# A change to a kernel

A Trainium2 kernel in raw Bass. Each change is traced through the code before it is run; then its result is given, and at the end why.

## The inputs

From the reference program:

~~~python
D_MODEL = 1024
BATCH = 1
SEQ = 1024
DEPTH = 1
CHUNK = 64
D_MIX = D_MODEL
SB_HEADS = 8
SB_HEAD_DIM = 64
D_SB = SB_HEADS * SB_HEAD_DIM
CONV_GROUPS = 8
D_CONV = D_MIX - D_SB
CONV_WIDTH = 3
Q_BLOCK = 128
D_IN_PROJ = 3 * D_SB + 3 * D_CONV
PEER_HEADS = 8
N_KEYS = 128
N_EXPERTS = N_KEYS * N_KEYS
D_KEY = 256
D_HALF = D_KEY // 2
TOPK_HALF = 16
TOPK = 16
TOKEN_BLOCK = 128
EPS = 1e-6
kernel_name = "hymba_stickbreak_shortconv_peer_block"
_drawn_inputs = setup_inputs
def setup_inputs(seed: int = 0) -> dict:
    key = jax.random.key(seed)
    ks = jax.random.split(key, 16)
    f32 = jnp.float32
    def gain(k, n):
        return (1.0 + 0.02 * jax.random.normal(k, (DEPTH, n))).astype(f32)
    return {
        "x": jax.random.normal(ks[0], (BATCH, SEQ, D_MODEL), f32),
        "norm1_g": gain(ks[1], D_MODEL),
        "w_in": jax.random.normal(ks[2], (DEPTH, D_MODEL, D_IN_PROJ), f32) * D_MODEL ** -0.5,
        "q_norm_g": gain(ks[3], SB_HEAD_DIM),
        "k_norm_g": gain(ks[4], SB_HEAD_DIM),
        "conv_w": jax.random.normal(ks[5], (DEPTH, CONV_WIDTH, D_CONV), f32) * CONV_WIDTH ** -0.5,
        "sb_out_g": gain(ks[6], D_SB),
        "conv_out_g": gain(ks[7], D_CONV),
        "w_out": jax.random.normal(ks[8], (DEPTH, D_MIX, D_MODEL), f32) * D_MIX ** -0.5,
        "norm2_g": gain(ks[9], D_MODEL),
        "peer_w_q": jax.random.normal(ks[10], (DEPTH, D_MODEL, PEER_HEADS * D_KEY), f32) * D_MODEL ** -0.5,
        "peer_sub_keys": jax.random.normal(ks[11], (DEPTH, 2, N_KEYS, D_HALF), f32) * D_HALF ** -0.5,
        "peer_u": jax.random.normal(ks[12], (DEPTH, N_EXPERTS, D_MODEL), f32) * D_MODEL ** -0.5,
        "peer_v": jax.random.normal(ks[13], (DEPTH, N_EXPERTS, D_MODEL), f32) * 0.5,
    }
def setup_inputs(seed=0):
    import zlib
    import numpy as np
    out = dict(_drawn_inputs(seed))
    spreads = {}
    factors = {'q_norm_g': 11.161,
     'k_norm_g': 15.521,
     'conv_out_g': 2.81,
     'sb_out_g': 5.178,
     'norm2_g': 3.55}
    for name, (base, spread) in spreads.items():
        noise = np.random.default_rng([zlib.crc32(name.encode()), seed]).standard_normal(out[name].shape)
        drawn = base * np.exp(spread * noise) if base else spread * noise
        out[name] = __import__('jax').numpy.asarray(drawn.astype(out[name].dtype))
    for name, factor in factors.items():
        out[name] = (out[name] * factor).astype(out[name].dtype)
    return out
~~~

## The kernel

This version passes the check below. Parts that the changes do not touch are left out, as marked.

~~~python
from contextlib import ExitStack
import concourse.bass as bass
from concourse import mybir
F32 = mybir.dt.float32
BF16 = mybir.dt.bfloat16
U32 = mybir.dt.uint32
I32 = mybir.dt.int32
ALU = mybir.AluOpType
ACT = mybir.ActivationFunctionType
AX_X = mybir.AxisListType.X
P = 128
D = 1024
S = 1024
BLOCKS = S // P
KD = D // P
HEADS = 8
DH = 64
DSB = HEADS * DH
CH = DSB // P
SCALE = DH ** -0.5
PH = 8
TOPK = 16
NKEYS = 128
PICKS = PH * TOPK
GROUP = 4
GROUPS = PICKS // GROUP
U_SLOTS = 8
V_SLOTS = 16
W_SLOTS = 4
PIECES = 48
PIECE_Q, PIECE_K, PIECE_V, PIECE_XC, PIECE_C, PIECE_B, PIECE_OUT, PIECE_PEER = 0, 4, 8, 12, 16, 20, 24, 32
EPS = 1e-6
# ... lines 33 to 40 stand in the diff
        def sb(name, shape, dt=F32):
            return ctx.enter_context(nc.sbuf_tensor(name, shape, dt))
        def ps(name, shape):
            return ctx.enter_context(nc.psum_tensor(name, shape, F32))
        def sem(name):
            return ctx.enter_context(nc.semaphore(name))
# ... lines 47 to 49 left out
        kT = sb("kT", [P, CH, S])
        vals_sb = sb("vals_sb", [P, BLOCKS, DSB])
        x_next = sb("x_next", [P, D])
        x_mix = sb("x_mix", [P, D])
        h_next = sb("h_next", [P, D])
        h_mix = sb("h_mix", [P, D])
        hT = sb("hT", [P, KD, P])
        g2_all = sb("g2_all", [P, D])
        ra = sb("ra", [P, S + 1])
        rb = sb("rb", [P, S])
        rc = sb("rc", [P, S])
        rd = sb("rd", [P, S])
        band = sb("band", [P, S + 7 * P], BF16)
        qT = sb("qT", [P, CH, P])
        uT = sb("uT", [P, CH, P + 2])
        cvT = sb("cvT", [P, CH, P])
        sbT = sb("sbT", [P, CH, P])
        diag = sb("diag", [P, 2, GROUP, P])
        keysT = sb("keysT", [P, 2 * NKEYS])
        ident = sb("ident", [P, P])
        ones = sb("ones", [P, 1])
        chan_sb = sb("chan_sb", [P, C_END])
        iota_i = sb("iota_i", [P, TOPK], I32)
        iota_f = sb("iota_f", [P, TOPK])
        top_v = sb("top_v", [P, 2 * PH, TOPK])
        top_i = sb("top_i", [P, 2 * PH, TOPK], U32)
        sum_v = sb("sum_v", [P, PH, TOPK])
        sum_p = sb("sum_p", [P, PH, TOPK], U32)
        top_f = rd[:, 0:256].rearrange("p (c k) -> p c k", c=2 * PH)
        pos = rd[:, 256:512].bitcast(U32).rearrange("p (i k) -> p i k", i=2)
        pos_f = rd[:, 512:768].rearrange("p (i k) -> p i k", i=2)
        sel = rd[:, 768:1024].rearrange("p (i k) -> p i k", i=2)
        gate_e = sb("gate_e", [P, PH, TOPK])
# ... lines 83 to 89 left out
        ss = sb("ss", [P, 2 * HEADS])
        rs_a = sb("rs_a", [P, 2 * HEADS])
        rs_t = sb("rs_t", [P, 2 * HEADS])
        inv1 = sb("inv1", [P, 1])
        invqk = sb("invqk", [P, 2 * HEADS])
        ss2 = sb("ss2", [P, 2])
        inv2 = sb("inv2", [P, 2])
        invh = sb("invh", [P, 1])
# ... lines 98 to 101 left out
        pz = ps("pz", [P, S])
        pt = ps("pt", [P, 1024])
        pm = ps("pm", [P, 1024])
        po = pm[:, 512:1024]
        consts_in = sem("consts_in")
# ... lines 107 to 112 stand in the diff
        h_ready = sem("h_ready")
        h_turned = sem("h_turned")
        hT_ready = sem("hT_ready")
        qk_sq = sem("qk_sq")
        qk_norm = sem("qk_norm")
        v_kept = sem("v_kept")
# ... lines 119 to 124 stand in the diff
        cv_ss = sem("cv_ss")
        cv_ss_kept = sem("cv_ss_kept")
        z_psum = sem("z_psum")
        z_masked = sem("z_masked")
        beta_ready = sem("beta_ready")
        a_ready = sem("a_ready")
        a_turned = sem("a_turned")
        aT_ready = sem("aT_ready")
        av_done = sem("av_done")
        sb_kept = sem("sb_kept")
        sb_turned = sem("sb_turned")
        sbT_ready = sem("sbT_ready")
        h2_ready = sem("h2_ready")
        h2_turned = sem("h2_turned")
        h2T_ready = sem("h2T_ready")
        pq_ready = sem("pq_ready")
        s_psum = sem("s_psum")
        s_ready = sem("s_ready")
        s_ranked = sem("s_ranked")
        gate_arg = sem("gate_arg")
# ... lines 145 to 149 left out
        x_mix_set = sem("x_mix_set")
# ... lines 151 to 162 left out
        def wait(eng, s, value):
            if not (isinstance(value, int) and value <= 0):
                eng.wait_ge(s, value)
        def apart(eng):
            eng.sem_inc(passed, 1)
        def grid(ap, n):
            return ap.rearrange("p (a b) -> p a b", a=n)
        def spread(ap, n):
            return ap.unsqueeze(2).to_broadcast([ap.shape[0], ap.shape[1], n])
        block = ctx.enter_context(nc.Block())
        @block.sync
        def _(sp):
            sp.dma_start(chan_sb[:], chan).then_inc(consts_in, 16)
# ... lines 176 to 184 stand in the diff
                sp.wait_ge(acc_free, b + 2)
                sp.dma_start(out[bass.ds(b * P, P), :], x_mix[:]).then_inc(y_out, 16)
                sp.wait_ge(y_out, 16 * (b + 1))
                sp.sem_inc(x_mix_free, 1)
            sp.sem_inc(x_mix_free, 1)
# ... lines 190 to 194 left out
            sp.wait_ge(y_out, 16 * BLOCKS)
        @block.gpsimd
        def _(pool):
            nc.gpsimd.memset(ident[:], 0.0).then_inc(consts_set, 1)
            nc.gpsimd.memset(band[:], 0.0).then_inc(consts_set, 1)
            nc.gpsimd.iota(iota_i[:], [[1, TOPK]], base=0, channel_multiplier=0).then_inc(iota_set, 1)
            nc.gpsimd.memset(ones[:], 1.0).then_inc(consts_set, 1)
# ... lines 202 to 213 left out
            def two_rounds(b, m):
                for r in range(2):
                    first = m * 2 * V_SLOTS + r * V_SLOTS
                    nc.gpsimd.tensor_copy(idx_now[:, r, :], idx_mix[:, bass.ds(first, V_SLOTS)]).then_inc(idx_slice, 1)
                    pool.wait_ge(idx_slice, (b * (PICKS // V_SLOTS)) + 2 * m + r + 1)
                    apart(pool)
                    for g in range(V_SLOTS // GROUP):
                        n = b * GROUPS + (2 * m + r) * (V_SLOTS // GROUP) + g
                        wait(pool, dots_done, n + 1 - U_SLOTS // GROUP)
# ... lines 223 to 228 left out
                        wait(pool, group_done, n + 1 - V_SLOTS // GROUP)
# ... lines 230 to 243 left out
                    two_rounds(b, m)
        @block.tensor
        def _(pe):
# ... lines 247 to 360 stand in the diff
                    pe.wait_ge(acc_free, b + 1)
                for j in range(GROUP):
                    k = n * GROUP + j
                    pe.wait_ge(v_in[k % V_SLOTS], 16 * (b * (PICKS // V_SLOTS) + k // V_SLOTS + 1))
                    for half in range(2):
                        mm = nc.tensor.matmul(acc[:, half * 512:(half + 1) * 512], diag[:, n % 2, j, :],
                                              v_ring[:, k % V_SLOTS, half * 512:(half + 1) * 512],
                                              start=(k == 0), stop=(k == PICKS - 1))
# ... lines 369 to 446 stand in the diff
                act.wait_ge(wgt_ready, b * GROUPS + n + 1)
                if n == 0:
                    act.wait_ge(acc_free, b + 1)
                else:
                    wait(act, group_done, b * GROUPS + n - 1)
                for j in range(GROUP):
                    a = nc.scalar.activation(diag[:, n % 2, j, :], ident[:], copy, scale=wgt[:, n % 2, j:j + 1])
                a.then_inc(diag_ready, 1)
            def gelu(b, n):
                act.wait_ge(dots_done, b * GROUPS + n + 1)
                nc.scalar.activation(acts[:, n % 2, :], dots[:, n % 2, :], ACT.Gelu).then_inc(gelu_done, 1)
            def take(b):
                act.wait_ge(picks_ready, b + 1)
                nc.scalar.activation(h_mix[:], h_next[:], copy).then_inc(h_mix_set, 1)
                nc.scalar.activation(gate_mix[:], gate_next[:].rearrange("p h k -> p (h k)"),
                                     copy).then_inc(h_mix_set, 1)
            def take_residual(b):
                act.wait_ge(x_mix_free, b + 1)
# ... lines 465 to 489 stand in the diff
        def _(dve):
            V = nc.vector
            count = {"here": 0, "front": 0}
            def step(ins):
                ins.then_inc(own_v, 1)
                count["here"] += 1
            def settle(b):
                dve.wait_ge(own_v, b * count["front"] + count["here"])
            def inverse_root(b, o, sums, n, scale, done=None):
                a, t = rs_a[:, 0:n], rs_t[:, 0:n]
                step(V.tensor_scalar(a, sums, scale, EPS, ALU.mult, ALU.add))
                settle(b)
                step(V.tensor_scalar(o.bitcast(I32), a.bitcast(I32), 1, None, ALU.logical_shift_right))
                settle(b)
                step(V.tensor_scalar(o.bitcast(I32), o.bitcast(I32), -1.0, MAGIC, ALU.mult, ALU.add))
                settle(b)
                for i in range(4):
                    step(V.tensor_tensor(t, o, o, ALU.mult))
                    settle(b)
                    step(V.scalar_tensor_tensor(t, t, -0.5, a, ALU.mult, ALU.mult))
                    settle(b)
                    last = V.scalar_tensor_tensor(o, t, 1.5, o, ALU.add, ALU.mult)
                    if i == 3 and done is not None:
                        last.then_inc(done, 1)
                    else:
                        step(last)
# ... lines 516 to 535 stand in the diff
                apart(dve)
                row = lambda r, c: r[:, o + c * NKEYS:o + (c + 1) * NKEYS]
                for c in range(4):
                    step(V.max(top_v[:, 4 * q + c, 0:8], row(rb, c)))
# ... lines 540 to 547 left out
                for c in range(4):
                    step(V.max(top_v[:, 4 * q + c, 8:16], row(rc, c)))
                settle(b)
                apart(dve)
                for c in range(4):
# ... lines 553 to 560 stand in the diff
                step(V.tensor_tensor(rc[:].rearrange("p (h i j) -> p h i j", h=4, i=TOPK), first, second, ALU.add))
                settle(b)
                apart(dve)
# ... lines 564 to 574 left out
                for c in range(4):
                    step(V.max(sum_v[:, h0 + c, 8:16], row(ra, c)))
                settle(b)
                apart(dve)
# ... lines 579 to 619 stand in the diff
                    inverse_root(b, invqk[:], ss[:], 2 * HEADS, 1.0 / DH)
                    for i in range(2):
                        V.tensor_tensor(grid(rb[:, i * 512:(i + 1) * 512], HEADS),
# ... lines 623 to 639 stand in the diff
                        settle(b)
                        for c in range(CH):
# ... lines 642 to 690 stand in the diff
                    step(V.reciprocal(rden[:], den[:]))
                    settle(b)
                    wait(dve, h_mix_set, 2 * b)
                    step(V.tensor_tensor(gate_next[:], gate_e[:], spread(rden[:], TOPK), ALU.mult))
                    wait(dve, idx_taken, b)
                    V.scalar_tensor_tensor(idx_next[:], sel[:, 0, :], float(NKEYS), sel[:, 1, :], ALU.mult,
                                           ALU.add).then_inc(picks_ready, 1)
            def weights(b, n):
                dve.wait_ge(gelu_done, b * GROUPS + n + 1)
                V.tensor_tensor(wgt[:, n % 2, :], acts[:, n % 2, :], gate_mix[:, n * GROUP:(n + 1) * GROUP],
                                ALU.mult).then_inc(wgt_ready, 1)
            def dot(b, n):
                for j in range(GROUP):
                    k = n * GROUP + j
                    dve.wait_ge(u_in[k % U_SLOTS], 16 * (b * (PICKS // U_SLOTS) + k // U_SLOTS + 1))
                    u = u_ring[:, k % U_SLOTS, :]
                    d = V.tensor_tensor_reduce(u, u, h_mix[:], 1.0, 0.0, ALU.mult, ALU.add,
                                               dots[:, n % 2, j:j + 1])
                d.then_inc(dots_done, 1)
            def finish(b):
                dve.wait_ge(group_done, (b + 1) * GROUPS)
                dve.wait_ge(x_mix_set, b + 1)
                V.tensor_tensor(x_mix[:], acc[:], x_mix[:], ALU.add).then_inc(acc_free, 1)
# ... lines 714 to 719 left out
            step(V.tensor_copy(iota_f[:], iota_i[:]))
            settle(0)
# ... lines 722 to 739 stand in the diff
            for n in range(GROUPS):
                if n >= 1:
                    weights(BLOCKS - 1, n - 1)
# ... lines 743 to 781 left out
~~~

## The check

Each version is built for the chip and then run in the instruction-level simulator with its race detector on. The run must end, and the outputs must be finite and agree with the reference within bounds. A version can fail by a data race, a semaphore race, a deadlock, NaN or inf, wrong values, a read of memory that it has not written, or a refusal by the build. The simulator fills memory that was never written with NaN and refuses most reads of bytes that still belong to an earlier tile.

## Change 1, to the kernel above

~~~diff
--- before.py
+++ after.py
@@ -33,8 +33,22 @@
 MASKED = -1e30
 TAKEN = -3e38
 MAGIC = float(0x5F3759DF)
-FRONT_AT = 2
-SLICES = 30
+S_NORM1 = 0
+S_PROJ = 2
+S_QK = 5
+S_HEAD = 7
+S_CONV = 6
+S_SB = 16
+S_OUT = 17
+S_NORM2 = 20
+S_PEER = 21
+S_RANK = 24
+S_JOIN = 27
+S_LAST = 29
+PIECES_AT = {S_PROJ: (0, 3), S_PROJ + 1: (3, 6), S_PROJ + 2: (6, 9), S_PROJ + 3: (9, 12),
+             **{S_CONV + i: (12 + 2 * i, 14 + 2 * i) for i in range(6)},
+             S_OUT: (24, 27), S_OUT + 1: (27, 30), S_OUT + 2: (30, 32),
+             S_PEER: (32, 35), S_PEER + 1: (35, 38), S_PEER + 2: (38, 41), S_PEER + 3: (41, 44), S_PEER + 4: (44, 48)}
 C_G1, C_CONV, C_GCV, C_GSB, C_GQ, C_GK, C_END = 0, 8, 20, 24, 28, 29, 30
 def build(nc, x, wstream, chan, keys, norm2_g, peer_u, peer_v, out):
     with ExitStack() as ctx:
@@ -107,6 +121,7 @@
         consts_set = sem("consts_set")
         iota_set = sem("iota_set")
         x_in = sem("x_in")
+        residual_in = sem("residual_in")
         w_in = [sem(f"w_in{i}") for i in range(W_SLOTS)]
         piece_done = sem("piece_done")
         norm1 = sem("norm1")
@@ -119,6 +134,7 @@
         qk_turned = sem("qk_turned")
         qkT_ready = sem("qkT_ready")
         xc_kept = sem("xc_kept")
+        u_ready = sem("u_ready")
         cv_raw = sem("cv_raw")
         cv_sq = sem("cv_sq")
         cvT_ready = sem("cvT_ready")
@@ -176,9 +192,12 @@
             sp.dma_start(keysT[:], keys).then_inc(consts_in, 16)
             sp.dma_start(g2_all[:], norm2_g.to_broadcast([P, D])).then_inc(consts_in, 16)
             def loads(b):
-                wait(sp, x_mix_set, b)
-                sp.dma_start(x_next[:], x[bass.ds(b * P, P), :]).then_inc(x_in, 16)
+                wait(sp, s_ranked, 4 * b)
+                sp.dma_start(rb[:], x[bass.ds(b * P, P), :]).then_inc(x_in, 16)
                 for j in range(PIECES):
+                    if j == PIECE_OUT - W_SLOTS:
+                        wait(sp, x_mix_set, b)
+                        sp.dma_start(x_next[:], x[bass.ds(b * P, P), :]).then_inc(residual_in, 16)
                     wait(sp, piece_done, b * PIECES + j - W_SLOTS + 1)
                     sp.dma_start(w_ring[:, j % W_SLOTS, :], wstream[j]).then_inc(w_in[j % W_SLOTS], 16)
             def store(b):
@@ -247,114 +266,108 @@
             def piece(b, j):
                 pe.wait_ge(w_in[j % W_SLOTS], 16 * (b * (PIECES // W_SLOTS) + j // W_SLOTS + 1))
                 return w_ring[:, j % W_SLOTS, :]
-            def rows(b, first, o, o2=None):
-                for j in range(4):
-                    w = piece(b, first + j)
-                    for i in range(2):
-                        k = 2 * j + i
-                        mm = nc.tensor.matmul(o, hT[:, k, :], w[:, i * 512:(i + 1) * 512],
-                                              start=(k == 0), stop=(k == KD - 1))
-                    mm.then_inc(piece_done, 1)
-            def columns(b, first, o):
-                for c in range(4):
-                    w = piece(b, first + c)
-                    for k in range(KD):
-                        mm = nc.tensor.matmul(o[:, c * P:(c + 1) * P], w[:, k * P:(k + 1) * P], hT[:, k, :],
-                                              start=(k == 0), stop=(k == KD - 1))
-                    mm.then_inc(piece_done, 1)
+            def product(b, j):
+                w = piece(b, j)
+                if j < PIECE_XC:
+                    o = (pm[:, 0:512], pm[:, 512:1024], pz[:, 0:512])[j // 4]
+                    terms = [(o, hT[:, k, :], w[:, (k % 2) * 512:(k % 2 + 1) * 512], k == 0, k == KD - 1)
+                             for k in (2 * (j % 4), 2 * (j % 4) + 1)]
+                elif PIECE_OUT <= j < PIECE_PEER:
+                    o, half = (pm, pz)[(j - PIECE_OUT) // 4], (j % 4) // 2
+                    src = (sbT, cvT)[half]
+                    terms = [(o[:, half * 512:(half + 1) * 512], src[:, c, :],
+                              w[:, (c % 2) * 512:(c % 2 + 1) * 512], c == 0, c == CH - 1)
+                             for c in (2 * (j % 2), 2 * (j % 2) + 1)]
+                else:
+                    q = (j - PIECE_PEER) // 4
+                    bank = 0 if j < PIECE_OUT else (q % 2) * 512
+                    o = pm[:, bank + (j % 4) * P:bank + (j % 4 + 1) * P]
+                    terms = [(o, w[:, k * P:(k + 1) * P], hT[:, k, :], k == 0, k == KD - 1) for k in range(KD)]
+                for o, left, right, start, stop in terms:
+                    mm = nc.tensor.matmul(o, left, right, start=start, stop=stop)
+                mm.then_inc(piece_done, 1)
             def turn(dst, src, tiles):
                 for t in range(tiles):
                     mm = nc.tensor.transpose(dst[:, t * P:(t + 1) * P], src[:, t * P:(t + 1) * P], ident[:])
                 return mm
-            def attend(b, i):
-                if i >= 2:
-                    h = i - 2
-                    pe.wait_ge(aT_ready, b * HEADS + h + 1)
-                    for t in range(BLOCKS):
-                        mm = nc.tensor.matmul(po[:, h * DH:(h + 1) * DH], rd[:, t * P:(t + 1) * P],
-                                              vals_sb[:, t, h * DH:(h + 1) * DH],
-                                              start=(t == 0), stop=(t == BLOCKS - 1))
-                    mm.then_inc(av_done, 1)
-                if i < HEADS:
-                    if i == 0:
-                        pe.wait_ge(v_kept, b + 1)
-                        pe.wait_ge(cv_raw, b + 1)
-                        pe.wait_ge(qkT_ready, 2 * b + 2)
-                    wait(pe, z_masked, b * HEADS + i)
-                    r = DH * (i % 2)
-                    for half in range(2):
-                        mm = nc.tensor.matmul(pz[:, half * 512:(half + 1) * 512], qT[r:r + DH, i // 2, :],
-                                              kT[r:r + DH, i // 2, half * 512:(half + 1) * 512],
-                                              start=True, stop=True)
-                    mm.then_inc(z_psum, 1)
-                if 1 <= i <= HEADS:
-                    pe.wait_ge(a_ready, b * HEADS + i)
-                    wait(pe, aT_ready, b * HEADS + i - 1)
+            def scores(b, i):
+                if i == 0:
+                    pe.wait_ge(v_kept, b + 1)
+                    pe.wait_ge(qkT_ready, 2 * b + 2)
+                wait(pe, z_masked, b * HEADS + i)
+                r = DH * (i % 2)
+                for half in range(2):
+                    mm = nc.tensor.matmul(pz[:, half * 512:(half + 1) * 512], qT[r:r + DH, i // 2, :],
+                                          kT[r:r + DH, i // 2, half * 512:(half + 1) * 512],
+                                          start=True, stop=True)
+                mm.then_inc(z_psum, 1)
+            def values(b, h):
+                pe.wait_ge(aT_ready, b * HEADS + h + 1)
+                for t in range(BLOCKS):
+                    mm = nc.tensor.matmul(po[:, h * DH:(h + 1) * DH], rd[:, t * P:(t + 1) * P],
+                                          vals_sb[:, t, h * DH:(h + 1) * DH],
+                                          start=(t == 0), stop=(t == BLOCKS - 1))
+                mm.then_inc(av_done, 1)
+            def peer_scores(b, q):
+                pe.wait_ge(pq_ready, 4 * b + q + 1)
+                if q >= 2:
+                    pe.wait_ge(s_ready, 4 * b + q - 1)
+                o = (q % 2) * 512
+                for c in range(4):
+                    mm = nc.tensor.matmul(pz[:, o + c * P:o + (c + 1) * P], rd[:, o + c * P:o + (c + 1) * P],
+                                          keysT[:, (c % 2) * NKEYS:(c % 2 + 1) * NKEYS],
+                                          start=True, stop=True)
+                mm.then_inc(s_psum, 1)
+            def early(b, t):
+                if t == S_QK + 1:
+                    pe.wait_ge(qk_norm, 2 * b + 2)
+                    turn(pt, rb, 8).then_inc(qk_turned, 1)
+                if S_HEAD < t <= S_HEAD + HEADS:
+                    h = t - S_HEAD - 1
+                    pe.wait_ge(a_ready, b * HEADS + h + 1)
+                    if h >= 1:
+                        pe.wait_ge(aT_ready, b * HEADS + h)
                     turn(pt, rb, BLOCKS).then_inc(a_turned, 1)
-            def front(b, s):
-                if s == 0:
+            def late(b, t):
+                if t == S_NORM1 + 1:
                     pe.wait_ge(h_ready, b + 1)
                     wait(pe, h2T_ready, b)
                     turn(pt, ra, KD).then_inc(h_turned, 1)
-                if s == 1:
+                if S_HEAD < t <= S_HEAD + HEADS:
+                    values(b, t - S_HEAD - 1)
+                if S_HEAD - 1 <= t < S_HEAD - 1 + HEADS:
+                    scores(b, t - S_HEAD + 1)
+                if t == S_CONV + 6:
+                    pe.wait_ge(cv_sq, b + 1)
+                    for c in range(CH):
+                        mm = nc.tensor.matmul(pm[:, 0:1], h_next[:, 512 + c * P:512 + (c + 1) * P], ones[:],
+                                              start=(c == 0), stop=(c == CH - 1))
+                    mm.then_inc(cv_ss, 1)
+                if t == S_SB:
+                    pe.wait_ge(sb_kept, b + 1)
+                    turn(pt, rd, CH).then_inc(sb_turned, 1)
+                if t == S_NORM2:
+                    pe.wait_ge(h2_ready, b + 1)
+                    turn(pt, h_next, KD).then_inc(h2_turned, 1)
+                if t == S_PROJ:
                     pe.wait_ge(hT_ready, b + 1)
                     wait(pe, s_ready, b * 4)
-                    rows(b, PIECE_Q, pm[:, 0:512])
-                    rows(b, PIECE_K, pm[:, 512:1024])
-                if s == 2:
-                    rows(b, PIECE_V, pz[:, 0:512])
-                if s == 3:
-                    pe.wait_ge(qk_norm, 2 * b + 2)
-                    turn(pt, rb, 8).then_inc(qk_turned, 1)
-                    columns(b, PIECE_XC, pm[:, 0:512])
-                    columns(b, PIECE_C, pm[:, 512:1024])
-                if s == 4:
-                    columns(b, PIECE_B, pz[:, 512:1024])
-                if s == 5:
-                    pe.wait_ge(cv_sq, b + 1)
-                    for c in range(CH):
-                        mm = nc.tensor.matmul(pm[:, 0:1], rc[:, 512 + c * P:512 + (c + 1) * P], ones[:],
-                                              start=(c == 0), stop=(c == CH - 1))
-                    mm.then_inc(cv_ss, 1)
-                if 5 <= s < 5 + HEADS + 2:
-                    attend(b, s - 5)
-                if s == 16:
-                    pe.wait_ge(sb_kept, b + 1)
-                    turn(pt, rd, CH).then_inc(sb_turned, 1)
-                if s == 17:
+                if t == S_CONV + 2:
+                    pe.wait_ge(xc_kept, b + 1)
+                if t == S_CONV + 4:
+                    pe.wait_ge(u_ready, b + 1)
+                if t == S_OUT:
                     pe.wait_ge(sbT_ready, b + 1)
                     pe.wait_ge(cvT_ready, b + 1)
                     pe.wait_ge(cv_ss_kept, b + 1)
-                    for n, o in enumerate((pm, pz)):
-                        for j in range(4):
-                            w = piece(b, PIECE_OUT + 4 * n + j)
-                            src, bank = (sbT, o[:, 0:512]) if j < 2 else (cvT, o[:, 512:1024])
-                            for i in range(2):
-                                c = (2 * j + i) % CH
-                                mm = nc.tensor.matmul(bank, src[:, c, :], w[:, i * 512:(i + 1) * 512],
-                                                      start=(c == 0), stop=(c == CH - 1))
-                            mm.then_inc(piece_done, 1)
-                if s == 19:
-                    pe.wait_ge(h2_ready, b + 1)
-                    turn(pt, h_next, KD).then_inc(h2_turned, 1)
-                if 20 <= s < 24:
-                    q = s - 20
-                    if q == 0:
-                        pe.wait_ge(h2T_ready, b + 1)
-                    if q >= 2:
-                        pe.wait_ge(pq_ready, 4 * b + q - 1)
-                    columns(b, PIECE_PEER + 4 * q, pm[:, (q % 2) * 512:(q % 2) * 512 + 512])
-                if 21 <= s < 25:
-                    q = s - 21
-                    pe.wait_ge(pq_ready, 4 * b + q + 1)
-                    if q >= 2:
-                        pe.wait_ge(s_ready, 4 * b + q - 1)
-                    o = (q % 2) * 512
-                    for c in range(4):
-                        mm = nc.tensor.matmul(pz[:, o + c * P:o + (c + 1) * P], rd[:, o + c * P:o + (c + 1) * P],
-                                              keysT[:, (c % 2) * NKEYS:(c % 2 + 1) * NKEYS],
-                                              start=True, stop=True)
-                    mm.then_inc(s_psum, 1)
+                if t == S_PEER:
+                    pe.wait_ge(h2T_ready, b + 1)
+                for j in range(*PIECES_AT.get(t, (0, 0))):
+                    if j in (PIECE_PEER + 8, PIECE_PEER + 12):
+                        pe.wait_ge(pq_ready, 4 * b + (j - PIECE_PEER) // 4 - 1)
+                    product(b, j)
+                if S_PEER + 2 <= t < S_PEER + 6:
+                    peer_scores(b, t - S_PEER - 2)
             def mix(b, n):
                 pe.wait_ge(diag_ready, b * GROUPS + n + 1)
                 if n == 0:
@@ -369,78 +382,76 @@
                 mm.then_inc(group_done, 1)
             pe.wait_ge(consts_in, 48)
             pe.wait_ge(consts_set, 5)
-            for s in range(SLICES):
-                front(0, s)
+            for t in range(S_LAST + 1):
+                early(0, t)
+                late(0, t)
             with pe.Fori(1, BLOCKS) as b:
-                for n in range(GROUPS):
-                    if n >= 1:
-                        mix(b - 1, n - 1)
-                    if n >= FRONT_AT:
-                        front(b, n - FRONT_AT)
+                for t in range(GROUPS):
+                    early(b, t)
+                    if t >= 1:
+                        mix(b - 1, t - 1)
+                    late(b, t)
                 mix(b - 1, GROUPS - 1)
             for n in range(GROUPS):
                 mix(BLOCKS - 1, n)
         @block.scalar
         def _(act):
             copy = ACT.Copy
-            def front(b, s):
-                if s == 0:
+            def front(b, t):
+                if t == S_NORM1 + 1:
                     act.wait_ge(norm1, b + 1)
-                    nc.scalar.activation(ra[:, 0:D], x_next[:], copy, scale=inv1[:]).then_inc(h_ready, 1)
-                if s == 1:
+                    nc.scalar.activation(ra[:, 0:D], rb[:], copy, scale=inv1[:]).then_inc(h_ready, 1)
+                if t == S_QK:
+                    act.wait_ge(piece_done, b * PIECES + PIECE_K + 4)
                     for i in range(2):
-                        act.wait_ge(piece_done, b * PIECES + PIECE_Q + 4 * (i + 1))
                         nc.scalar.activation(rc[:, i * 512:(i + 1) * 512], pm[:, i * 512:(i + 1) * 512],
                                              ACT.Square).then_inc(qk_sq, 1)
-                if s == 2:
-                    act.wait_ge(piece_done, b * PIECES + PIECE_V + 4)
-                    nc.scalar.activation(vals_sb[:, bass.ds(b, 1), :], pz[:, 0:512].unsqueeze(1),
-                                         copy).then_inc(v_kept, 1)
-                if s == 3:
+                if t == S_QK + 1:
                     act.wait_ge(qk_turned, b + 1)
                     nc.scalar.activation(qT[:], grid(pt[:, 0:512], CH), copy,
                                          scale=chan_sb[:, C_GQ:C_GQ + 1]).then_inc(qkT_ready, 1)
                     nc.scalar.activation(kT[:, :, bass.ds(b * P, P)], grid(pt[:, 512:1024], CH), copy,
                                          scale=chan_sb[:, C_GK:C_GK + 1]).then_inc(qkT_ready, 1)
+                    act.wait_ge(piece_done, b * PIECES + PIECE_V + 4)
+                    nc.scalar.activation(vals_sb[:, bass.ds(b, 1), :], pz[:, 0:512].unsqueeze(1),
+                                         copy).then_inc(v_kept, 1)
+                if t == S_CONV + 2:
                     act.wait_ge(piece_done, b * PIECES + PIECE_XC + 4)
-                    nc.scalar.activation(rc[:, 0:512], pm[:, 0:512], copy).then_inc(xc_kept, 1)
-                if s == 4:
+                    nc.scalar.activation(h_next[:, 0:512], pm[:, 0:512], copy).then_inc(xc_kept, 1)
+                if t == S_CONV + 6:
                     act.wait_ge(cv_raw, b + 1)
-                    nc.scalar.activation(rc[:, 512:1024], rc[:, 0:512], ACT.Square).then_inc(cv_sq, 1)
-                if 5 <= s < 5 + HEADS + 1:
-                    i = s - 5
-                    if i >= 1:
-                        act.wait_ge(a_turned, b * HEADS + i)
-                        wait(act, av_done, b * HEADS + i - 1)
-                        if i == 1:
-                            wait(act, s_psum, 4 * b)
-                        nc.scalar.activation(rd[:], pt[:], copy).then_inc(aT_ready, 1)
-                    if i < HEADS:
-                        act.wait_ge(z_masked, b * HEADS + i + 1)
-                        if i == 0:
-                            act.wait_ge(cv_ss, b + 1)
-                            act.wait_ge(cvT_ready, b + 1)
-                        nc.scalar.activation(rb[:], ra[:, 0:S], ACT.Sigmoid, scale=SCALE)
-                        nc.scalar.activation(rc[:], ra[:, 0:S], ACT.Sigmoid, scale=-SCALE).then_inc(beta_ready, 1)
-                if s == 15:
+                    nc.scalar.activation(h_next[:, 512:1024], h_next[:, 0:512], ACT.Square).then_inc(cv_sq, 1)
+                if S_HEAD < t <= S_HEAD + HEADS:
+                    h = t - S_HEAD - 1
+                    act.wait_ge(a_turned, b * HEADS + h + 1)
+                    wait(act, av_done, b * HEADS + h)
+                    if h == 0:
+                        wait(act, s_psum, 4 * b)
+                    nc.scalar.activation(rd[:], pt[:], copy).then_inc(aT_ready, 1)
+                if S_HEAD <= t < S_HEAD + HEADS:
+                    i = t - S_HEAD
+                    act.wait_ge(z_masked, b * HEADS + i + 1)
+                    nc.scalar.activation(rb[:], ra[:, 0:S], ACT.Sigmoid, scale=SCALE)
+                    nc.scalar.activation(rc[:], ra[:, 0:S], ACT.Sigmoid, scale=-SCALE).then_inc(beta_ready, 1)
+                if t == S_SB:
                     act.wait_ge(av_done, (b + 1) * HEADS)
                     nc.scalar.activation(rd[:, 0:512], po, copy).then_inc(sb_kept, 1)
-                if s == 19:
+                if t == S_NORM2 + 1:
                     act.wait_ge(h2_turned, b + 1)
                     nc.scalar.activation(hT[:], grid(pt[:], KD), copy).then_inc(h2T_ready, 1)
-                if 21 <= s < 25:
-                    q, o = s - 21, ((s - 21) % 2) * 512
+                if S_RANK <= t < S_RANK + 4:
+                    q, o = t - S_RANK, ((t - S_RANK) % 2) * 512
                     act.wait_ge(s_psum, 4 * b + q + 1)
                     if q >= 2:
                         act.wait_ge(s_ranked, 4 * b + q - 1)
                     nc.scalar.activation(rb[:, o:o + 512], pz[:, o:o + 512], copy).then_inc(s_ready, 1)
-                if 20 <= s < 24:
-                    q, o = s - 20, ((s - 20) % 2) * 512
+                if S_PEER + 2 <= t < S_PEER + 6:
+                    q, o = t - S_PEER - 2, ((t - S_PEER - 2) % 2) * 512
                     act.wait_ge(piece_done, b * PIECES + PIECE_PEER + 4 * (q + 1))
                     if q == 0:
                         act.wait_ge(sb_turned, b + 1)
                     nc.scalar.activation(rd[:, o:o + 512], pm[:, o:o + 512], copy).then_inc(pq_ready, 1)
-                if s == 28:
+                if t == S_LAST:
                     act.wait_ge(gate_arg, b + 1)
                     nc.scalar.activation(gate_e[:], gate_e[:], ACT.Exp).then_inc(gate_exp, 1)
             def diagonals(b, n):
@@ -465,25 +476,24 @@
                 nc.scalar.activation(x_mix[:], x_next[:], copy).then_inc(x_mix_set, 1)
             act.wait_ge(consts_in, 48)
             act.wait_ge(consts_set, 5)
-            for s in range(SLICES):
-                front(0, s)
+            for t in range(S_LAST + 1):
+                front(0, t)
             with act.Fori(1, BLOCKS) as b:
                 take(b - 1)
-                for n in range(GROUPS):
-                    if n >= 1:
-                        diagonals(b - 1, n - 1)
-                    gelu(b - 1, n)
-                    if n == FRONT_AT - 1:
+                for t in range(GROUPS):
+                    if t >= 1:
+                        diagonals(b - 1, t - 1)
+                    front(b, t)
+                    gelu(b - 1, t)
+                    if t == 1:
                         take_residual(b - 1)
-                    if n >= FRONT_AT:
-                        front(b, n - FRONT_AT)
                 diagonals(b - 1, GROUPS - 1)
             take(BLOCKS - 1)
             for n in range(GROUPS):
                 if n >= 1:
                     diagonals(BLOCKS - 1, n - 1)
                 gelu(BLOCKS - 1, n)
-                if n == FRONT_AT - 1:
+                if n == 1:
                     take_residual(BLOCKS - 1)
             diagonals(BLOCKS - 1, GROUPS - 1)
         @block.vector
@@ -516,20 +526,19 @@
                         settle(b)
             def square_sum(b, src, junk, o):
                 step(V.tensor_tensor_reduce(junk, src, src, 1.0, 0.0, ALU.mult, ALU.add, o))
-            def attend(b, i):
-                if 1 <= i <= HEADS:
-                    dve.wait_ge(beta_ready, b * HEADS + i)
-                    step(V.tensor_tensor_scan(ra[:, 0:S][:, ::-1], rc[:, ::-1], rc[:, ::-1], 1.0,
-                                              ALU.mult, ALU.bypass))
-                    settle(b)
-                    V.tensor_tensor(rb[:], rb[:], ra[:, 1:S + 1], ALU.mult).then_inc(a_ready, 1)
-                if i < HEADS:
-                    dve.wait_ge(z_psum, b * HEADS + i + 1)
-                    if 1 <= i:
-                        dve.wait_ge(a_ready, b * HEADS + i)
-                    apart(dve)
-                    V.tensor_tensor(ra[:, 0:S], pz[:], band[:, bass.ds((BLOCKS - 1 - b) * P, S)],
-                                    ALU.add).then_inc(z_masked, 1)
+            def mask(b, i):
+                dve.wait_ge(z_psum, b * HEADS + i + 1)
+                if i >= 1:
+                    dve.wait_ge(a_ready, b * HEADS + i)
+                apart(dve)
+                V.tensor_tensor(ra[:, 0:S], pz[:], band[:, bass.ds((BLOCKS - 1 - b) * P, S)],
+                                ALU.add).then_inc(z_masked, 1)
+            def stick(b, i):
+                dve.wait_ge(beta_ready, b * HEADS + i + 1)
+                step(V.tensor_tensor_scan(ra[:, 0:S][:, ::-1], rc[:, ::-1], rc[:, ::-1], 1.0,
+                                          ALU.mult, ALU.bypass))
+                settle(b)
+                V.tensor_tensor(rb[:], rb[:], ra[:, 1:S + 1], ALU.mult).then_inc(a_ready, 1)
             def rank(b, q):
                 dve.wait_ge(s_ready, 4 * b + q + 1)
                 o = (q % 2) * 512
@@ -553,8 +562,7 @@
                     i = V.max_index(top_i[:, 4 * q + c, 8:16], top_v[:, 4 * q + c, 8:16], row(rc, c))
                 i.then_inc(s_ranked, 1)
             def combine(b, q):
-                if q == 0:
-                    dve.wait_ge(s_ranked, 4 * (b + 1))
+                dve.wait_ge(s_ranked, 4 * b + 3 + q)
                 h0 = 4 * q
                 first = top_v[:, 2 * h0:2 * h0 + 8:2, :].unsqueeze(3).to_broadcast([P, 4, TOPK, TOPK])
                 second = top_v[:, 2 * h0 + 1:2 * h0 + 8:2, :].unsqueeze(2).to_broadcast([P, 4, TOPK, TOPK])
@@ -579,41 +587,87 @@
                 for c in range(4):
                     step(V.max_index(sum_p[:, h0 + c, 8:16], sum_v[:, h0 + c, 8:16], row(ra, c)))
                 settle(b)
-            def look_up(b):
-                flat = sum_p[:].rearrange("p h k -> p (h k)")
-                step(V.tensor_scalar(pos[:, 0, :], flat, 4, None, ALU.logical_shift_right))
-                step(V.tensor_scalar(pos[:, 1, :], flat, 15, None, ALU.bitwise_and))
-                step(V.tensor_copy(top_f[:], top_i[:]))
-                settle(b)
-                step(V.tensor_copy(pos_f[:], pos[:]))
-                settle(b)
-                for q in range(2):
-                    k0 = q * 64
-                    for half, r in ((0, ra), (1, rc)):
-                        hot = r[:, 0:1024].rearrange("p (k a) -> p k a", a=TOPK)
-                        step(V.tensor_tensor(hot, iota_f[:].unsqueeze(1).to_broadcast([P, 64, TOPK]),
-                                             spread(pos_f[:, half, k0:k0 + 64], TOPK), ALU.is_equal))
-                    settle(b)
-                    for half, r in ((0, ra), (1, rc)):
-                        hot = r[:, 0:1024].rearrange("p (h k a) -> p h k a", h=4, a=TOPK)
-                        step(V.tensor_tensor(hot, hot, top_f[:, 8 * q + half:8 * q + 8:2, :].unsqueeze(2)
-                                             .to_broadcast([P, 4, TOPK, TOPK]), ALU.mult))
-                    settle(b)
-                    for half, r in ((0, ra), (1, rc)):
-                        hot = r[:, 0:1024].rearrange("p (k a) -> p k a", a=TOPK)
-                        step(V.tensor_reduce(sel[:, half, k0:k0 + 64], hot, AX_X, ALU.add))
-                    settle(b)
-            def front(b, s):
-                if s == 0:
+            def look_up(b, q):
+                if q == 0:
+                    flat = sum_p[:].rearrange("p h k -> p (h k)")
+                    step(V.tensor_scalar(pos[:, 0, :], flat, 4, None, ALU.logical_shift_right))
+                    step(V.tensor_scalar(pos[:, 1, :], flat, 15, None, ALU.bitwise_and))
+                    step(V.tensor_copy(top_f[:], top_i[:]))
+                    settle(b)
+                    step(V.tensor_copy(pos_f[:], pos[:]))
+                    settle(b)
+                k0 = q * 64
+                for half, r in ((0, ra), (1, rc)):
+                    hot = r[:, 0:1024].rearrange("p (k a) -> p k a", a=TOPK)
+                    step(V.tensor_tensor(hot, iota_f[:].unsqueeze(1).to_broadcast([P, 64, TOPK]),
+                                         spread(pos_f[:, half, k0:k0 + 64], TOPK), ALU.is_equal))
+                settle(b)
+                for half, r in ((0, ra), (1, rc)):
+                    hot = r[:, 0:1024].rearrange("p (h k a) -> p h k a", h=4, a=TOPK)
+                    step(V.tensor_tensor(hot, hot, top_f[:, 8 * q + half:8 * q + 8:2, :].unsqueeze(2)
+                                         .to_broadcast([P, 4, TOPK, TOPK]), ALU.mult))
+                settle(b)
+                for half, r in ((0, ra), (1, rc)):
+                    hot = r[:, 0:1024].rearrange("p (k a) -> p k a", a=TOPK)
+                    step(V.tensor_reduce(sel[:, half, k0:k0 + 64], hot, AX_X, ALU.add))
+                settle(b)
+            def early(b, t):
+                if t == S_NORM1:
                     dve.wait_ge(x_in, 16 * (b + 1))
-                    square_sum(b, x_next[:], ra[:, 0:D], ss[:, 0:1])
+                    square_sum(b, rb[:], ra[:, 0:D], ss[:, 0:1])
                     settle(b)
                     inverse_root(b, inv1[:], ss[:, 0:1], 1, 1.0 / D, done=norm1)
-                if s == 1:
+                if t == S_PROJ:
                     dve.wait_ge(h_turned, b + 1)
                     V.tensor_tensor(hT[:], grid(pt[:], KD), spread(chan_sb[:, C_G1:C_G1 + KD], P),
                                     ALU.mult).then_inc(hT_ready, 1)
-                if s == 2:
+                if S_HEAD <= t < S_HEAD + HEADS:
+                    mask(b, t - S_HEAD)
+                if t == S_CONV + 4:
+                    step(V.tensor_copy(uT[:, :, 0:2], uT[:, :, P:P + 2]))
+                    settle(b)
+                    dve.wait_ge(xc_kept, b + 1)
+                    dve.wait_ge(piece_done, b * PIECES + PIECE_C + 4)
+                    V.tensor_tensor(uT[:, :, 2:P + 2], grid(pm[:, 0:512], CH), grid(h_next[:, 0:512], CH),
+                                    ALU.mult).then_inc(u_ready, 1)
+                if t == S_CONV + 6:
+                    dve.wait_ge(piece_done, b * PIECES + PIECE_B + 4)
+                    V.tensor_tensor(grid(h_next[:, 0:512], CH), grid(pm[:, 0:512], CH),
+                                    grid(h_next[:, 512:1024], CH), ALU.mult).then_inc(cv_raw, 1)
+                    dve.wait_ge(cv_raw, b + 1)
+                    V.tensor_tensor(cvT[:], grid(h_next[:, 0:512], CH), spread(chan_sb[:, C_GCV:C_GCV + CH], P),
+                                    ALU.mult).then_inc(cvT_ready, 1)
+                if t == S_CONV + 7:
+                    dve.wait_ge(cv_ss, b + 1)
+                    V.tensor_copy(ss2[:, 1:2], pm[:, 0:1]).then_inc(cv_ss_kept, 1)
+                if t == S_OUT:
+                    dve.wait_ge(sb_turned, b + 1)
+                    V.tensor_tensor(sbT[:], grid(pt[:, 0:512], CH), spread(chan_sb[:, C_GSB:C_GSB + CH], P),
+                                    ALU.mult).then_inc(sbT_ready, 1)
+                if t == S_NORM2:
+                    dve.wait_ge(residual_in, 16 * (b + 1))
+                    for i in range(2):
+                        for n, o in enumerate((pm, pz)):
+                            if i == 0:
+                                dve.wait_ge(piece_done, b * PIECES + PIECE_OUT + 4 * (n + 1))
+                            xs = x_next[:, n * 512:(n + 1) * 512]
+                            step(V.scalar_tensor_tensor(xs, o[:, i * 512:(i + 1) * 512], inv2[:, i:i + 1], xs,
+                                                        ALU.mult, ALU.add))
+                        settle(b)
+                    square_sum(b, x_next[:], ra[:, 0:D], ss[:, 0:1])
+                    settle(b)
+                    inverse_root(b, invh[:], ss[:, 0:1], 1, 1.0 / D)
+                    V.scalar_tensor_tensor(h_next[:], x_next[:], invh[:], g2_all[:], ALU.mult,
+                                           ALU.mult).then_inc(h2_ready, 1)
+                if t in (S_JOIN, S_JOIN + 1):
+                    combine(b, t - S_JOIN)
+                if t == S_JOIN + 1:
+                    V.tensor_tensor(gate_e[:], sum_v[:], sum_v[:, :, 0:1].to_broadcast([P, PH, TOPK]),
+                                    ALU.subtract).then_inc(gate_arg, 1)
+                if t == S_LAST:
+                    look_up(b, 1)
+            def late(b, t):
+                if t == S_QK:
                     dve.wait_ge(qk_sq, 2 * (b + 1))
                     step(V.tensor_reduce(ss[:], grid(rc[:], 2 * HEADS), AX_X, ALU.add))
                     settle(b)
@@ -623,17 +677,12 @@
                                         grid(pm[:, i * 512:(i + 1) * 512], HEADS),
                                         spread(invqk[:, i * HEADS:(i + 1) * HEADS], DH),
                                         ALU.mult).then_inc(qk_norm, 1)
-                if s == 3:
-                    step(V.tensor_copy(uT[:, :, 0:2], uT[:, :, P:P + 2]))
-                    settle(b)
-                    dve.wait_ge(xc_kept, b + 1)
-                    dve.wait_ge(piece_done, b * PIECES + PIECE_C + 4)
-                    step(V.tensor_tensor(uT[:, :, 2:P + 2], grid(pm[:, 512:1024], CH), grid(rc[:, 0:512], CH),
-                                         ALU.mult))
-                if s == 4:
-                    y = grid(rc[:, 512:1024], CH)
+                if S_HEAD <= t < S_HEAD + HEADS:
+                    stick(b, t - S_HEAD)
+                if t == S_CONV + 4:
+                    y = grid(h_next[:, 512:1024], CH)
                     tap = lambda w, c: chan_sb[:, C_CONV + w * CH + c:C_CONV + w * CH + c + 1]
-                    settle(b)
+                    dve.wait_ge(u_ready, b + 1)
                     for c in range(CH):
                         step(V.tensor_scalar(y[:, c, :], uT[:, c, 0:P], tap(0, c), None, ALU.mult))
                     for w in (1, 2):
@@ -642,49 +691,16 @@
                             step(V.scalar_tensor_tensor(y[:, c, :], uT[:, c, w:w + P], tap(w, c), y[:, c, :],
                                                         ALU.mult, ALU.add))
                     settle(b)
-                    dve.wait_ge(piece_done, b * PIECES + PIECE_B + 4)
-                    V.tensor_tensor(grid(rc[:, 0:512], CH), grid(pz[:, 512:1024], CH), y,
-                                    ALU.mult).then_inc(cv_raw, 1)
-                    dve.wait_ge(cv_raw, b + 1)
-                    V.tensor_tensor(cvT[:], grid(rc[:, 0:512], CH), spread(chan_sb[:, C_GCV:C_GCV + CH], P),
-                                    ALU.mult).then_inc(cvT_ready, 1)
-                if s == 5:
-                    dve.wait_ge(cv_ss, b + 1)
-                    V.tensor_copy(ss2[:, 1:2], pm[:, 0:1]).then_inc(cv_ss_kept, 1)
-                if 5 <= s < 5 + HEADS + 1:
-                    attend(b, s - 5)
-                if s == 15:
+                if t == S_SB:
                     dve.wait_ge(sb_kept, b + 1)
                     square_sum(b, rd[:, 0:512], rb[:, 0:512], ss2[:, 0:1])
                     settle(b)
                     inverse_root(b, inv2[:], ss2[:], 2, 1.0 / DSB)
-                if s == 16:
-                    dve.wait_ge(sb_turned, b + 1)
-                    V.tensor_tensor(sbT[:], grid(pt[:, 0:512], CH), spread(chan_sb[:, C_GSB:C_GSB + CH], P),
-                                    ALU.mult).then_inc(sbT_ready, 1)
-                if s == 18:
-                    for n, o in enumerate((pm, pz)):
-                        dve.wait_ge(piece_done, b * PIECES + PIECE_OUT + 4 * (n + 1))
-                        xs = x_next[:, n * 512:(n + 1) * 512]
-                        step(V.scalar_tensor_tensor(xs, o[:, 0:512], inv2[:, 0:1], xs, ALU.mult, ALU.add))
-                        settle(b)
-                        step(V.scalar_tensor_tensor(xs, o[:, 512:1024], inv2[:, 1:2], xs, ALU.mult, ALU.add))
-                    settle(b)
-                    square_sum(b, x_next[:], ra[:, 0:D], ss[:, 0:1])
-                    settle(b)
-                    inverse_root(b, invh[:], ss[:, 0:1], 1, 1.0 / D)
-                    V.scalar_tensor_tensor(h_next[:], x_next[:], invh[:], g2_all[:], ALU.mult,
-                                           ALU.mult).then_inc(h2_ready, 1)
-                if 22 <= s < 26:
-                    rank(b, s - 22)
-                if s in (26, 27):
-                    combine(b, s - 26)
-                if s == 27:
-                    V.tensor_tensor(gate_e[:], sum_v[:], sum_v[:, :, 0:1].to_broadcast([P, PH, TOPK]),
-                                    ALU.subtract).then_inc(gate_arg, 1)
-                if s == 28:
-                    look_up(b)
-                if s == 29:
+                if S_RANK <= t < S_RANK + 4:
+                    rank(b, t - S_RANK)
+                if t == S_JOIN + 1:
+                    look_up(b, 0)
+                if t == S_LAST:
                     dve.wait_ge(gate_exp, b + 1)
                     step(V.tensor_reduce(den[:], gate_e[:], AX_X, ALU.add))
                     settle(b)
@@ -722,18 +738,19 @@
             set_up = count["here"]
             dve.wait_ge(consts_in, 48)
             dve.wait_ge(consts_set, 5)
-            for s in range(SLICES):
-                front(0, s)
+            for t in range(S_LAST + 1):
+                early(0, t)
+                late(0, t)
             count["front"] = count["here"] - set_up
             with dve.Fori(1, BLOCKS) as b:
                 count["here"] = set_up
                 dve.wait_ge(h_mix_set, 2 * b)
-                for n in range(GROUPS):
-                    if n >= 1:
-                        weights(b - 1, n - 1)
-                    dot(b - 1, n)
-                    if n >= FRONT_AT:
-                        front(b, n - FRONT_AT)
+                for t in range(GROUPS):
+                    if t >= 1:
+                        weights(b - 1, t - 1)
+                    early(b, t)
+                    dot(b - 1, t)
+                    late(b, t)
                 weights(b - 1, GROUPS - 1)
                 finish(b - 1)
             dve.wait_ge(h_mix_set, 2 * BLOCKS)
~~~

### Trace

1. The hunks, in order.
- Constants: slot numbers replace `FRONT_AT` and `SLICES`; `PIECES_AT` maps slot to weight pieces.
- Semaphores: `residual_in` and `u_ready` are added.
- SP: x goes first into `rb` after `s_ranked`; `x_next` is loaded before piece 20.
- PE: `product` replaces `rows`/`columns`; XC, C and B all use `pm[:, 0:512]`; attention is split into `scores`, `values` and `early`/`late`.
- ACT: norm1 reads `rb`; conv scratch moves from `rc` to `h_next`; slots are renumbered.
- DVE: `attend` becomes `mask` and `stick`; `combine` waits differ; `look_up` is halved; conv and the residual are rescheduled.
- Loops: each engine interleaves the front of b with the mixing of b-1, 32 slots a trip.

2. Piece coverage. Slots 2..5 give 0..11, slots 6..11 give 12..23, slots 17..19 give 24..31, and slots 21..25 give 32..47. That is 48 pieces in order, so `w_ring[j % 4]` and the `piece_done` totals hold. `product` has k = 2(j%4)+i with weight half k%2, as before. In the output pieces c%2 selects the same half and `half = (j % 4) // 2` the same source. XC uses bank 0 explicitly although its q is negative.

3. `rb` as the landing buffer. SP waits `s_ranked` at 4b, so all four ranks of b-1 are done; the printed parts of `combine` and `look_up` touch `rc`, `ra` and `rd`. The middle of `combine` is left out. DVE reads `rb` after `x_in` 16(b+1). ACT reads it after `norm1`, and the next writer, the `qk_norm` multiply, first waits `qk_sq`, which ACT issues later. For b=0 the wait is skipped and nothing else has used `rb`.

4. `x_next`. Its load waits `x_mix_set` at b, which is `take_residual(b-1)` at ACT slot 1, before piece 20. Could SP stall? That copy waits `x_mix_free` at b; the preset increment and stores 0..b-2 supply b. The loop that calls `loads` and `store` is left out, but `loads` waited `x_mix_set` at b before the change too. DVE waits `residual_in` 16(b+1) at slot 20 before reading.

5. `h_next` as conv scratch. Is picks data still being copied from it? `take(b-1)` copies it, and DVE waits `h_mix_set` 2b before the front; ACT's later `norm1` wait carries that back. ACT writes the low half at slot 8, and DVE writes taps to the high half at slot 10. DVE overwrites the low half after its own `u_ready` wait. ACT squares into the high half after `cv_raw`. PE reads that half and posts `cv_ss`, which DVE awaits at slot 13, before the slot 20 write of `h_next`. The low half's `cvT` read is covered by `cvT_ready`, then PE's output pieces, then `piece_done`.

6. `pm` bank 0. Q is read by ACT and DVE; PE waits `qk_norm` 2b+2 at slot 6 before XC. XC completes in slot 7; ACT copies at slot 8 and PE waits `xc_kept` before C. C completes in slot 9; DVE multiplies at slot 10 and PE waits `u_ready` before B. B completes in slot 11, DVE reads at slot 12, and `cv_sq` follows `cv_raw` before the `pm[:, 0:1]` matmul. `cv_ss_kept` precedes the output pieces. Meanwhile `po` sits in the other bank; the Trainium skill's PSUM page limits a first matmul's clearing to its own bank, so the two do not disturb each other.

7. `pz` and `pt`. V goes to `pz[:, 0:512]`; `scores(0)` waits `v_kept`. B no longer lives in `pz`, so the removed `cv_raw` wait guards nothing there. `scores(i)` waits for i masks. For `pt`, `hT_ready` precedes the qk turn, `qkT_ready` precedes head 0's turn, `aT_ready` each later one, `sbT_ready` the h2 turn, and `h2T_ready` the next block's.

8. Heads. Head 0: scores PE slot 6, mask DVE early 7, sigmoids ACT 7, stick DVE late 7, turn PE early 8, `rd` copy ACT 8, values PE late 8. Head 4 runs slots 10..12, and head 7 has scores 13, mask 14, values 15. `mask(i)` waits `a_ready` 8b+i before overwriting `ra`; for i=0 the reader of `ra` was the h turn, closed by `h_turned`. ACT's sigmoids for i≥1 follow `a_turned` of head i-1, freeing `rb` and `rc`. For i=0 the removed `cv_ss` and `cvT_ready` waits guarded `rc`, which conv no longer uses.

9. Cycle of waits? Within slot t, DVE early needs PE late t-1 or older; ACT front needs DVE early t and PE early t at most; PE early needs DVE late t-1; PE late needs ACT front t or DVE early t; DVE late needs ACT front t. `mix(t-1)` needs `diagonals(t-1)`, ahead of `front(t)`, and `weights(t-1)`, ahead of `early(t)`; gelu t-1 is already in slot t-1. Pool can supply group t while mixing lags by one, since its V wait is four groups back. Slot 23: piece 40 waits `pq_ready` 4b+1, which ACT posts at 23 after piece 35, done at 22. Slot 25: piece 44 waits 4b+2, posted at 24. No edge points to a later slot.

10. PEER buffers. ACT writes `rd[:, 0:512]` for q=2 at slot 25 after the same slot's `s_psum` 4b+2 wait, so `peer_scores(0)` is done; q=3 at 26 follows `s_psum` 4b+3. `peer_scores(2)` waits `s_ready` 4b+1 before rewriting bank 0 of `pz`. `rb` for q≥2 waits `s_ranked` 4b+q-1.

11. `combine(0)` now runs before `rank(3)`. It reads `top_v` rows 0..7, made by ranks 0 and 1, and waits 4b+3, three ranks; that also ends rank 2's `rc` reads. It ends with `settle(b)`, so rank 3 may rewrite `rc`. `combine(1)` waits 4b+4 and reads rows 8..15. Is `top_i` complete for `look_up(b, 0)`? That 4b+4 wait closes it. The half calls keep `sel` and `pos_f` in `rd`; ACT next writes `rd` in the following block, after `take` has waited `picks_ready`.

12. `settle` counts. `early` and `late` run the same steps in each block, in the same order as the prologue; `weights` and `dot` add none. So b*front+here stays exact. `uT`: the halo copy settles before the write, and the taps wait `u_ready`. `ss2[:, 1:2]` is copied at slot 13 and read at slot 16 after later settles on VectorE, which the skill's TensorE page lists as strict FIFO.

13. Legality. Each DVE operation has at most one PSUM tensor, all its operands start at partition 0, and no buffer grew. Two semaphores are added; the total cannot be formed from the printed names.

14. Output accumulate at slot 20: both i=0 updates wait 28 and 32 pieces, then settle, then i=1. `inv2` was settled at slot 16.

15. No fault was found. The riskiest access is the x load into `rb`, closed by `wait(sp, s_ranked, 4 * b)`; next is `h_next` as scratch, closed by the `h_mix_set` wait. The remaining risk is in the omitted middles of `rank` and `combine`. The forecast is that the version passes.

Verdict before the run: it passes the check (chance of passing: 85 in 100).

### Result

The version passed the check.

## Why change 1 passed

A near version deadlocked:

~~~text
DeadlockException: Deadlock detected!
simulate(): machine quiescent with 7 timeline(s) still parked — deadlock:
  Core 0: DVE waits for an instruction of its own.
  The program has branches, so an instruction said to be still to come may never run.
  Core 0: DVE is stuck at I-4522 (TensorTensor, kernel.py:570): s_ranked (Sem142) is 3 and must be >= 4. DVE I-4579 (MaxIndex, kernel.py:562) would add 1, but comes 48 instructions after this wait, on the same engine; 4 more instructions would add to it.
[cut]
~~~

From that version to this one:

~~~diff
--- before.py
+++ after.py
@@ -563,6 +563,5 @@
                 i.then_inc(s_ranked, 1)
             def combine(b, q):
-                if q == 0:
-                    dve.wait_ge(s_ranked, 4 * (b + 1))
+                dve.wait_ge(s_ranked, 4 * b + 3 + q)
                 h0 = 4 * q
                 first = top_v[:, 2 * h0:2 * h0 + 8:2, :].unsqueeze(3).to_broadcast([P, 4, TOPK, TOPK])
~~~

The likeliest place to break was DVE's wait on its own count. `rank` posts `s_ranked` once per call and runs in `late` at slots 24 to 27; `combine` runs in `early` at slots 27 and 28. Within a slot `early` comes first, so `combine(b, 0)` is issued before `rank(b, 3)`, when only three ranks of that block stand ahead of it.

The near version had `if q == 0: dve.wait_ge(s_ranked, 4 * (b + 1))`, which asks for four. Its message shows exactly this: a TensorTensor stuck with `s_ranked` at 3, needing 4, while DVE I-4579 (MaxIndex) that would add 1 comes 48 instructions later on the same engine. The 4 places it in block 0.

This version waits `4 * b + 3 + q`. For q=0 that is 4b+3, which ranks 0 to 2 meet; for q=1 it is 4b+4, met because `rank(b, 3)` ran at the end of slot 27.

The weaker wait is enough for data: `combine(b, 0)` reads rows 0 to 7 of `top_v`, made by ranks 0 and 1.

The rule comes from the code and the message: an engine issues in program order, so it cannot wait for its own later increment.

On a chip. No chip run of this version is shown, and a pass in the simulator leaves that open.

The trace in hindsight. The forecast was right. 

Step 11 decided it: it places `combine(0)` before `rank(3)`, counts the 4b+3 wait as three ranks, and checks that only rows 0 to 7 are read. Step 9's list of cross-engine edges does not cover this DVE self-wait, and step 15 ranks the `rb` load above it.

Steps 3 and 11 rest partly on the left-out middles of `rank` and `combine`, step 4 on the left-out loop calling `loads`, and step 9's Pool claim on left-out Pool lines. In the simulator, the pass settles the doubt that step 15 leaves about `rank` and `combine`.

To carry over. When a software-pipelined kernel moves a consumer ahead of a producer on the same engine, count the increments issued before each self-wait and lower the threshold to them, then check that the reads need no later result.
